# A change to a kernel

A Trainium2 kernel in raw Bass. Each change is traced through the code before it is run; then its result is given, and at the end why.

## The inputs

From the reference program:

~~~python
D_MODEL = 1024
BATCH = 1
SEQ = 256
DEPTH = 2
NORM_EPS = 1e-6
D_FF = 2816
FFN_RES_SCALE = 0.5
A_HEADS = 8
A_HEAD_DIM = 64
A_PATTERNS = ((128, 1), (512, 4), (2048, 16))
A_BLOCK = 128
B_HEADS = 4
B_HEAD_DIM = 128
B_CONV = 4
B_CHUNK = 64
C_D_INNER = 2 * D_MODEL
C_HEAD_DIM = 64
C_HEADS = C_D_INNER // C_HEAD_DIM
C_GROUPS = 4
C_STATE = 128
C_CONV = 4
C_CHUNK = 64
A_WIDTH = A_HEADS * A_HEAD_DIM
B_WIDTH = B_HEADS * B_HEAD_DIM
EVEN_IN = 3 * A_WIDTH + 4 * B_WIDTH + 2 * B_HEADS
C_XBC = C_D_INNER + 2 * C_GROUPS * C_STATE
ODD_IN = C_D_INNER + C_XBC + C_HEADS
N_EVEN = (DEPTH + 1) // 2
N_ODD = DEPTH // 2
CTX_LEN = 256
GRID_W = 64
N_MIXERS = 3
DA_HEADS = 8
DA_HEAD_DIM = 64
DA_V_DIM = 2 * DA_HEAD_DIM
ROPE_F = DA_HEAD_DIM // 4
ROPE_THETA = 10000.0
Q_BLOCK = 128
FN_GROUPS = 8
FN_GROUP_DIM = D_MODEL // FN_GROUPS
HY_ORDER = 2
HY_EMB = 33
HY_BANDS = (HY_EMB - 1) // 2
HY_FILTER_HIDDEN = 64
HY_SIN_FREQ = 1.0
HY_FAST_DECAY = 0.3
HY_SLOW_DECAY = 1.5
TOP_K = 2
def setup_inputs(seed=0):
    out = dict(first_inputs(seed))
    for name, value in second_inputs(seed + 1).items():
        if name != "x":
            out[name + "_2"] = value
    return out
def setup_inputs(seed=0):
    import zlib
    import numpy as np
    out = dict(_drawn_inputs(seed))
    spreads = {}
    factors = {'odd_conv_b': 3.726,
     'ada_b_2': 2.765,
     'norm1_g_2': 8.0,
     'norm2_g_2': 7.253,
     'attn_lq1_2': 64.0,
     'attn_lk1_2': 64.0,
     'attn_lq2_2': 5.387,
     'attn_lk2_2': 4.903,
     'attn_subln_g_2': 8.0,
     'fnet_b_o_2': 59.048,
     'final_g_2': 8.131}
    for name, (base, spread) in spreads.items():
        noise = np.random.default_rng([zlib.crc32(name.encode()), seed]).standard_normal(out[name].shape)
        drawn = base * np.exp(spread * noise) if base else spread * noise
        out[name] = jnp.asarray(drawn.astype(out[name].dtype))
    for name, factor in factors.items():
        out[name] = (out[name] * factor).astype(out[name].dtype)
    return out
~~~

## The kernel

This version passes the check below. Parts that the changes do not touch are left out, as marked.

~~~python
from contextlib import ExitStack
import concourse.bass as bass
from concourse import mybir
F32 = mybir.dt.float32
F32R = mybir.dt.float32r
I32 = mybir.dt.int32
U32 = mybir.dt.uint32
ALU = mybir.AluOpType
ACT = mybir.ActivationFunctionType
AX_X = mybir.AxisListType.X
P = 128
TOKENS = 256
TB = TOKENS // P
DM = 1024
DC = DM // P
BANK = 512
# ... lines 17 to 80 left out
def bc_mid(ap, m):
    return ap.unsqueeze(1).to_broadcast([ap.shape[0], m, ap.shape[1]])
# ... lines 83 to 119 left out
def build_block_kernel(nc, t, const, out):
    ctx = ExitStack()
    with ctx:
# ... lines 123 to 153 left out
        identr = sb("identr", [P, P], F32R)
        negr = sb("negr", [P, P], F32R)
# ... lines 156 to 159 left out
        ps = ctx.enter_context(nc.psum_tensor("ps", [P, 8, BANK], F32))
# ... lines 161 to 318 left out
        def plan_up(w, n0, width, split=True):
# ... lines 320 to 335 left out
        def quarter(base, i):
            return scr[:, base + BANK * i:base + BANK * (i + 1)].rearrange("p (c n) -> p c n", c=4)
# ... lines 338 to 383 left out
        def o_slot(chunk):
            return (chunk + 8) % 16
# ... lines 386 to 482 left out
        def _(sp):
# ... lines 484 to 488 left out
            def first_load():
                src, chunks, width, _ = slots[0]
# ... lines 491 to 495 left out
            def load(s):
                src, chunks, width, _ = slots[s]
# ... lines 498 to 544 left out
        def _(pool):
# ... lines 546 to 612 left out
            for blocks in [rows_in[b:b + 2] for b in range(1, MAX_BLOCKS - 1, 2)] + [rows_in[MAX_BLOCKS - 1:]] + [
                    rows_out[b:b + 2] for b in range(N_EXPERTS - 2, MAX_BLOCKS, 2)]:
                flat = blocks.rearrange("b p n -> (b p n)").rearrange("(q j n) -> q j n", q=P, n=BANK)
                pool.dma_start(flat, bc_mid(zeros, flat.shape[1])).then_inc(rows_moved, 16)
# ... lines 617 to 644 left out
            step(pool.tensor_tensor(p_big, p_big, bc_mid(p_shift, TB), ALU.mult))
            step(pool.tensor_tensor(p_big, p_big, bc_mid(iota[:, P:P + 8], TB), ALU.add))
# ... lines 647 to 699 left out
        def granule(s, j):
            _, chunks, width, _ = slots[s]
# ... lines 702 to 707 left out
        def _(act):
# ... lines 709 to 806 left out
            def y_high(tb, base, bank, scale, shift):
# ... lines 808 to 814 left out
                act.activation(act_hi[:, base:base + 4, t], lat_y[:, 0:4, t], ACT.Copy).then_inc(ahi_done, 1)
                act.wait_ge(xt_done, n(xt_done))
                act.activation(act_hi[:, base + 4:base + 8, t], lat_y[:, 4:8, t], ACT.Copy).then_inc(ahi_done, 1)
# ... lines 818 to 850 left out
            def gated(ff, tbs=TB, beside=None, scaled=False, led=False):
                s = steps(ff)
                def hidden(i):
# ... lines 854 to 856 left out
                    base = 8 + 4 * (i % 2)
                    act.activation(act_hi[:, base:base + c, 0:tbs * P], src, ACT.Copy).then_inc(hhi_done, 1)
                for i, (_, width) in enumerate(s):
# ... lines 860 to 887 left out
            def even():
                base = gp[0] - 4
                ends = [4, 8, 12, 14, 18, 22, 26, 30]
                def out(k):
                    j = EV_ORDER[k]
                    act.wait_ge(gran_used, base + ends[k])
# ... lines 894 to 1028 left out
            def odd():
                base = gp[0] - 4
                ends = [4, 8, 10, 14, 18, 22, 26, 30, 34, 38, 42]
                def out(k):
                    j = OD_ORDER[k]
                    act.wait_ge(gran_used, base + ends[k])
# ... lines 1035 to 1090 left out
                def y_high(g, i, bank):
                    act.wait_ge(og_t, n(og_t))
                    for c in range(2):
                        chunk = 4 * g + 2 * i + c
                        ins = act.activation(act_hi[:, o_slot(chunk), :], ps[:, bank, c * TOKENS:(c + 1) * TOKENS], ACT.Copy,
                                             scale=colv[:, V_OON + chunk:V_OON + chunk + 1])
# ... lines 1097 to 1195 left out
            def diff_attention():
                base = gp[0] - 4
                def out(j, dst, bank, tbs, scale=1.0):
                    act.wait_ge(gran_used, base + 4 * (j + 1))
# ... lines 1200 to 1338 left out
        def _(dve):
# ... lines 1340 to 1410 left out
            def y_low(tb, base):
                t = slice(tb * P, (tb + 1) * P)
                for k in (0, 4):
                    dve.wait_ge(ahi_done, n(ahi_done))
                    dve.tensor_tensor(act_lo[:, base + k:base + k + 4, t], lat_y[:, k:k + 4, t],
                                      act_hi[:, base + k:base + k + 4, t].bitcast(F32), ALU.subtract).then_inc(alo_done, 1)
# ... lines 1417 to 1426 left out
            def add_post(tb, factor):
                dve.wait_ge(bt_done, n(bt_done))
                link(dve.reciprocal(rstd[:, tb:tb + 1], rt[:, tb:tb + 1]))
                for k in range(2):
                    cols = slice(k * BANK, (k + 1) * BANK)
                    dve.scalar_tensor_tensor(xn[:, tb, cols], ps[:, 2 * tb + k, :], rstd[:, tb:tb + 1], wbc[:, cols],
                                             ALU.mult, ALU.mult).then_inc(dve_link, 1)
                for k in range(2):
                    cols = slice(k * BANK, (k + 1) * BANK)
                    dve.wait_ge(dve_link, n(dve_link))
                    dve.scalar_tensor_tensor(h[:, tb, cols], xn[:, tb, cols], factor, h[:, tb, cols],
# ... lines 1438 to 1463 left out
            def gated(ff, tbs=TB, beside=None, scaled=False, sums=None, windows=None, row=False, led=False):
                s = steps(ff)
                def hidden(i):
# ... lines 1467 to 1469 left out
                    base = 8 + 4 * (i % 2)
                    dve.tensor_tensor(act_lo[:, base:base + c, 0:tbs * P], src,
                                      act_hi[:, base:base + c, 0:tbs * P].bitcast(F32), ALU.subtract).then_inc(hlo_done, 1)
                for i, (_, width) in enumerate(s):
# ... lines 1474 to 1536 left out
            def row_diag(col, dst=sg):
                dve.tensor_tensor(dst[:].rearrange("p (c n) -> p c n", c=DC), bc_mid(ident, DC), bc(col, P),
# ... lines 1539 to 1578 left out
            def even():
# ... lines 1580 to 1612 left out
                def off(T, level):
                    dve.tensor_tensor(d_off[T][level % 2], d_A[T], bc_mid(lev[:, level, :], 4), ALU.mult).then_inc(dl_off, 1)
# ... lines 1615 to 1624 left out
                softplus_in(two(w8(1)), two(w8(7)), e_ba[:, :, 4:8], bc_mid(m_dtb4, TB))
# ... lines 1626 to 1632 left out
                dve.scalar_tensor_tensor(two(w8(1)), two(w8(1)), -1.0, bc_mid(w8(11, 4), TB), ALU.mult, ALU.mult).then_inc(dl_g, 1)
# ... lines 1634 to 1637 left out
                dve.tensor_tensor(sz, sz, bc_mid(hnw, 8), ALU.mult)
# ... lines 1639 to 1655 left out
                for T in range(TB):
                    dve.tensor_tensor(d_A[T], bc_mid(tri, 4), bc(col(1, T), P), ALU.mult).then_inc(dl_lg, 1)
# ... lines 1658 to 1666 left out
                for T in range(TB):
# ... lines 1668 to 1671 left out
                    link(dve.tensor_tensor(d_Y[T], d_A[T], bc_mid(lev[:, 0, :], 4), ALU.mult))
                    dve.tensor_tensor(d_XT[T], bc_mid(ident, 4), d_Y[T], ALU.subtract).then_inc(dl_xt, 1)
# ... lines 1674 to 1721 left out
            def odd():
# ... lines 1723 to 1739 left out
                def weighted_x(g):
                    cols = slice(g * BANK, (g + 1) * BANK)
                    dve.wait_ge(o_tc, n(o_tc))
                    link(dve.tensor_tensor(eight(o_xdt[:, 0, :]), eight(o_x[:, 0, cols]), bc(of(T_DT, 0, g), C_DIM), ALU.mult))
                    dve.tensor_tensor(eight(o_xd), eight(o_xdt[:, 0, :]), bc(of(T_EDEC, 0, g), C_DIM), ALU.mult)
                    dve.tensor_tensor(eight(o_xdt[:, 1, :]), eight(o_x[:, 1, cols]), bc(of(T_DT, 1, g), C_DIM), ALU.mult).then_inc(og_x, 1)
                def segment(q):
# ... lines 1747 to 1751 left out
                    dve.tensor_tensor(seg, seg, bc_mid(o_cb[:, T * P:T * P + P], 4), ALU.mult).then_inc(og_m, 1)
# ... lines 1753 to 1759 left out
                def gate(g, T):
                    cols = slice(g * BANK, (g + 1) * BANK)
                    x = o_x[:, T, cols]
# ... lines 1763 to 1768 left out
                    dve.tensor_tensor(o_z[:, T, cols], o_z[:, T, cols], x, ALU.mult).then_inc(og_yz, 1)
# ... lines 1770 to 1772 left out
                def y_low(g, i, bank):
                    dve.wait_ge(og_hi, n(og_hi))
                    for c in range(2):
                        chunk = 4 * g + 2 * i + c
                        ins = dve.scalar_tensor_tensor(act_lo[:, o_slot(chunk), :], ps[:, bank, c * TOKENS:(c + 1) * TOKENS],
                                                       colv[:, V_OON + chunk:V_OON + chunk + 1], act_hi[:, o_slot(chunk), :].bitcast(F32),
# ... lines 1779 to 1787 left out
                softplus_in(two(T_X), two(T_ABS), two(T_X), bc_mid(m_dtb, TB))
# ... lines 1789 to 1794 left out
                dve.scalar_tensor_tensor(two(T_A), two(T_DT), -1.0, bc_mid(work[:, 0:32], TB), ALU.mult, ALU.mult)
                for k in range(2):
                    ins = dve.scalar_tensor_tensor(decays_twice[:, 64 * k:64 * k + 64].rearrange("p (b n) -> p b n", b=TB),
                                                   two(T_DT), -1.0, bc_mid(work[:, 0:32], TB), ALU.mult, ALU.mult)
# ... lines 1799 to 1888 left out
            def add_half(tb, bank, half=None):
                cols = slice(0, DM) if half is None else slice(BANK * half, BANK * half + BANK)
                link(dve.tensor_tensor(xn[:, tb, cols], banks(bank + 2 * tb, 2)[:, cols], wbc[:, cols], ALU.mult))
                return dve.tensor_tensor(h[:, tb, cols], h[:, tb, cols], xn[:, tb, cols], ALU.add)
# ... lines 1893 to 1953 left out
            def fourier():
# ... lines 1955 to 1974 left out
                for k in range(2):
                    dve.wait_ge(ft_c, 4 * k + 4)
                    first = f_z[:, 4 * k:4 * k + 4, 0]
                    dve.tensor_tensor(first, first, f_b16[:, 4 * k:4 * k + 4], ALU.add).then_inc(ft_w, 1)
# ... lines 1979 to 1993 left out
            def experts():
# ... lines 1995 to 2012 left out
                def best(value, oh):
                    link(dve.tensor_reduce(value, r_lg, AX_X, ALU.max))
                    link(dve.tensor_tensor(r_tmp, r_lg, bc(value, 8), ALU.is_ge))
                    link(dve.tensor_tensor(r_tmp, r_tmp, bc_mid(r_rev, TB), ALU.mult))
                    link(dve.tensor_reduce(r_g1, r_tmp, AX_X, ALU.max))
                    link(dve.tensor_tensor(oh, bc_mid(r_rev, TB), bc(r_g1, 8), ALU.is_equal))
# ... lines 2019 to 2027 left out
                def gather_half(k):
                    dve.wait_ge(mo_x, n(mo_x))
                    for c in range(4):
                        cols = slice(c * P, (c + 1) * P)
                        ins = dve.tensor_scalar(mo_xe[k][:, cols], ps[:, 5 + 2 * k, cols],
# ... lines 2033 to 2084 left out
                def moved_and_fetched(i):
                    if i == GATHERED_AT - 1:
                        dve.wait_ge(ro_act, 5)
                        fetched(0)
                    if i == GATHERED_AT:
                        fetched_scaled(0)
                    moved(i)
                    if i == FF_STEPS - 1:
                        fetched_added(0)
                        fetched(1)
                    if i == FF_STEPS:
                        fetched_scaled(1)
                        fetched_added(1)
                last = dve.value_load(eid[0:1, 12:13], min_val=N_EXPERTS - 1, max_val=N_EXPERTS + MAX_EXTRA - 1)
                first_gran, first_ahead, first_at = gp[0], ahead[0], dict(n.at)
                with dve.Fori(0, last) as b:
                    start_blocks(n, b)
                    gated(FF2, 1, moved)
                    lo_ahead(2)
                    end_blocks(n)
                gp[0], ahead[0], n.at = first_gran, first_ahead, first_at
                start_blocks(n, last)
                gated(FF2, 1, moved_and_fetched)
                lo_ahead(2)
                n.block = None
                dve.wait_ge(ctx_in, 48)
                dve.wait_ge(mo_end, n(mo_end))
                for nh in range(2):
                    cols = slice(nh * BANK, (nh + 1) * BANK)
                    dve.tensor_tensor(mo_ye[:, cols], ps[:, nh, :], wbc[:, cols], ALU.mult).then_inc(mo_end_y, 1)
                for nh in range(2):
                    cols = slice(nh * BANK, (nh + 1) * BANK)
                    for tb in range(TB):
                        dve.wait_ge(mo_end_c, n(mo_end_c))
                        ins = dve.tensor_tensor(h[:, tb, cols], h[:, tb, cols], ps[:, LAST_BANK[nh][tb], :], ALU.add)
                        if nh:
                            ins.then_inc(h_ready, 1)
                for tb in range(TB):
                    link(half_rstd(tb))
                    dve.scalar_tensor_tensor(xn[:, tb, :], h[:, tb, :], rstd[:, tb:tb + 1], fin_g, ALU.mult, ALU.mult).then_inc(fin, 1)
            dve.memset(xt[:, 0:P + BANK], 0.0)
            dve.memset(epsc[:], EPS).then_inc(rows_c, 1)
            dve.wait_ge(rows_t, 1)
            dve.tensor_copy(colv[:, V_NW:V_NW + 96], ps[:, 0, 0:96]).then_inc(rows_c, 1)
            dve.wait_ge(rows_c, 2)
            start(nw(0, 0))
            gated(FF1, scaled=True)
            dve.wait_ge(rows_t, 2)
            dve.tensor_copy(colv[:, 0:ROWS_A], ps[:, 4, 0:ROWS_A])
            dve.tensor_copy(colv[:, P:P + 96], ps[:, 4, P:P + 96])
            dve.tensor_copy(colv[:, V_ADAB:V_ADAB + 96], ps[:, 4, 256:352])
            dve.tensor_copy(identr[:], ident)
            dve.tensor_copy(negr[:], neg)
            dve.tensor_copy(colv[:, V_N1:V_N1 + 32], ps[:, 4, 352:384]).then_inc(rows_c, 1)
            boundary(0.5, nw(0, 2), 0)
            even()
            boundary(1.0, nw(0, 4), 0)
            gated(FF1, scaled=True, sums=0, windows=SUMS_FIRST)
            boundary(0.5, nw(1, 0), 0)
            gated(FF1, scaled=True, sums=0, windows=SUMS_SECOND)
            mod_columns(0)
            at_sum[0], credit[0] = 0, 0
            boundary(0.5, nw(1, 2), 4)
            odd()
            boundary(1.0, nw(1, 4), 0)
            gated(FF1, scaled=True, beside=context, windows=CTX_WINDOWS)
            to_attention(0.5)
            diff_attention()
            to_dense()
            row_diag(modv[:, MOD_G2:MOD_G2 + 8], rowd)
            gated(FF2, sums=1, windows=SUMS_DENSE, row=True, led=True)
            fourier()
            experts()
        @block.tensor
        def _(pe):
            n = Count()
            gp = [0]
            def three(out_ap, chunk, cols, g, o, width, start, stop):
                hi, lo = act_hi[:, chunk, cols], act_lo[:, chunk, cols]
                whi, wlo = w_hi[:, g % SPLITS, o:o + width], w_lo[:, g % SPLITS, o:o + width]
# ... lines 2165 to 2170 stand in the diff
                for g in range(gp[0], gp[0] + k):
                    c, width, _ = granule(g // 2, g % 2)
                    pe.wait_ge(lo_done, n.gran(g + 1))
                    for i in range(c):
# ... lines 2175 to 2181 stand in the diff
                    if between:
                        between(g - gp[0])
                gp[0] += k
            def h_transposes(tb, half, bank, first=False):
                if not first:
                    pe.wait_ge(hh_done, n(hh_done))
                for i in range(4):
                    c = 4 * half + i
                    ins = pe.transpose(ps[:, bank + i // 2, (i % 2) * P:(i % 2 + 1) * P], h[:, tb, c * P:(c + 1) * P], ident)
                ins.then_inc(ht_done, 1)
            def lead(bank, first=False):
                for tb in range(TB):
                    for k in range(4):
                        g = gp[0] + k
                        c, width, _ = granule(g // 2, g % 2)
                        pe.wait_ge(lo_done, g + 1)
                        pe.wait_ge(nlo_done, n(nlo_done))
                        for i in range(c):
                            ins = three(ps[:, bank + tb, 0:width], 2 * k + i, slice(tb * P, tb * P + P), g, i * width, width,
                                        k == 0 and i == 0, k == 3 and i == 1)
                        if tb:
                            ins.then_inc(gran_used, 1)
# ... lines 2204 to 2211 stand in the diff
                    g = gp[0] + i
                    pe.wait_ge(lo_done, n.gran(g + 1))
                    if alo and i % 2 == 0:
                        pe.wait_ge(alo_done, n(alo_done))
                    if ready is not None and i % 2 == 0:
                        pe.wait_ge(ready, n(ready))
                    for tb in range(tbs):
                        for nh in range(2):
                            ins = three(ps[:, bank + 2 * tb + nh, :], chunk, slice(tb * P, tb * P + P), g, nh * BANK, BANK,
                                        first and i == 0, final and i == len(chunks) - 1)
                    ins.then_inc(gran_used, 1)
                gp[0] += len(chunks)
            def tail(chunks, free=None, act_low=None, bank=0, beside=None):
                for tb in range(TB):
                    if act_low:
                        pe.wait_ge(*act_low[tb])
                    for k, chunk in enumerate(chunks):
                        g = gp[0] + k
                        pe.wait_ge(lo_done, g + 1)
                        for nh in range(2):
                            ins = three(ps[:, bank + 2 * tb + nh, :], chunk, slice(tb * P, tb * P + P), g, nh * BANK, BANK, False, k == 3)
                        if tb:
                            ins.then_inc(gran_used, 1)
                        elif k == 3:
                            ins.then_inc(br_done, 1)
                        if tb and k >= 2 and free is not None:
                            h_transposes(0, k - 2, free if k == 3 else 6)
                        if tb and beside is not None:
                            beside(k)
                gp[0] += 4
            def turn_half(tb, bank):
                pe.wait_ge(xn_done, n(xn_done))
                for c in range(DC):
                    ins = pe.transpose(ps[:, bank + c // 4, (c % 4) * P:(c % 4 + 1) * P], xn[:, tb, c * P:(c + 1) * P], ident)
                    if c % 4 == 3:
                        ins.then_inc(tp_done, 1)
            def to_attention():
                for k in range(4):
                    g = gp[0] + k
                    c, width, _ = granule(g // 2, g % 2)
                    pe.wait_ge(lo_done, g + 1)
                    pe.wait_ge(alo_done, n(alo_done))
                    for i in range(c):
                        for tb in range(TB):
                            three(ps[:, 4 + tb, 0:width], 2 * k + i, slice(tb * P, tb * P + P), g, i * width, width,
                                  k == 0 and i == 0, k == 3 and i == 1)
                    if k == 0:
                        turn_half(0, 0)
                    if k == 2:
                        turn_half(1, 2)
                for tb in range(TB):
                    lead_half(tb, 8, 6)
                gp[0] += 4
            def lead_half(tb, base, bank, beside=None):
                for k in range(4):
                    g = gp[0] + k
                    c, width, _ = granule(g // 2, g % 2)
                    pe.wait_ge(lo_done, g + 1)
                    if k % 2 == 0:
                        pe.wait_ge(alo_done, n(alo_done))
                    for i in range(c):
                        ins = three(ps[:, bank + tb, 0:width], base + 2 * k + i, slice(tb * P, tb * P + P), g, i * width, width,
                                    k == 0 and i == 0, k == 3 and i == 1)
                    if tb:
                        ins.then_inc(gran_used, 1)
                    if beside:
# ... lines 2278 to 2283 stand in the diff
            def gated(ff, tbs=TB, beside=None, scaled=False, closing=None, sums=None, windows=None, row=False, ready=None, led=False):
                s = steps(ff)
                last = len(s) - 1
                blocks = [slice(tb * P, tb * P + P) for tb in range(tbs)]
                def hidden(i):
                    c = s[i][1] // P
                    pe.wait_ge(hid_done, n(hid_done))
                    for k in range(c):
                        for tb in range(tbs):
                            o = (k * tbs + tb) * P
                            ins = pe.transpose(banks(6, tbs)[:, o:o + P], hp[:, tb * BANK + k * P:tb * BANK + k * P + P], ident)
                    ins.then_inc(hid_t, 1)
                def chunks(i):
                    return [8 + 4 * (i % 2) + k for k in range(s[i][1] // P)]
                late = not row
                def first_hidden(k):
                    if k == 0:
                        hidden(0)
                for i, (_, width) in enumerate(s):
                    per = grans(width)
                    if i:
                        pe.wait_ge(silu_done, n(silu_done))
                    if windows and i - 1 in windows:
                        pe.wait_ge(mod_red, n(mod_red))
                    if row and i == 1:
                        pe.wait_ge(row_read, n(row_read))
                    if i or not (scaled or led):
                        up(per, [(0, b, 4 + k) for k, b in enumerate(blocks)], first_hidden if late and i == 1 else None,
                           ready=None if i else ready)
                    if i:
                        pe.wait_ge(hlo_done, n(hlo_done))
                    up(per, [(0, b, 6 + k) for k, b in enumerate(blocks)])
                    if beside:
                        beside(i)
                    if row and i == 0:
                        pe.wait_ge(silu_done, n.last(silu_done) + 1)
                        row_broadcast(rowd, 4)
                    if windows and i in windows:
                        turn_context(windows[i]) if sums is None else turn_sums(sums, windows[i])
                    if i < last:
                        if i:
                            down(chunks(i - 1), i == 1, tbs=tbs)
                        if i or not late:
                            hidden(i)
                n(silu_done)
                if windows and last in windows:
                    n(mod_red)
                early = 1 if tbs == TB else 2
                rest = chunks(last - 1) + chunks(last)
                down(rest[0:early], tbs=tbs)
                hidden(last)
                if tbs == TB:
                    if closing:
                        closing()
                    down(rest[early:-4])
                    pe.wait_ge(hlo_done, n(hlo_done))
                    return rest[-4:]
                down(rest[early:4], tbs=tbs)
                pe.wait_ge(hlo_done, n(hlo_done))
                down(rest[4:], final=True, tbs=tbs)
            def row_broadcast(src=sg, bank=6):
                pe.wait_ge(diag_done, n(diag_done))
                for i in range(2):
                    ins = pe.matmul(ps[:, bank + i, :], ones, src[:, i * BANK:(i + 1) * BANK], start=True, stop=True)
                ins.then_inc(bc_ready, 1)
            def even():
                blocks = [slice(tb * P, tb * P + P) for tb in range(TB)]
                def project(k):
                    up(4 if k != 3 else 2, [(0, b, 4 + 2 * (k % 2) + i) for i, b in enumerate(blocks)])
                def to_convolve(f):
                    for i in range(2):
                        for c in (2 * i, 2 * i + 1):
                            for tb in range(TB):
                                o = (c % 2) * TOKENS + tb * P
                                ins = pe.transpose(ps[:, 2 * (f % 2) + i, o:o + P], e_raw[:, f, tb, c * P:(c + 1) * P], ident)
                        ins.then_inc(cv_tp, 1)
                def each(bank, fn):
                    for i in range(B_HEADS):
                        ins = fn(i, ps[:, bank, i * P:(i + 1) * P])
                    return ins
# ... lines 2364 to 2394 left out
                def decays(T, bank):
                    pe.wait_ge(dl_lg, n(dl_lg))
                    pe.matmul(ps[:, bank, :], identr[:], bc_mid(negr[:], 4), start=True, stop=False)
# ... lines 2398 to 2522 left out
            def odd():
# ... lines 2524 to 2543 left out
                def rows(g, q, bank):
                    T, m = q // 2, q % 2
                    pe.wait_ge(og_la, 1)
                    pe.matmul(ps[:, bank, :], identr[:], bc_mid(negr[:], 4), start=True, stop=False)
# ... lines 2548 to 2577 left out
                def half_down(chunks, tb, skip=0):
                    for k, chunk in enumerate(chunks):
                        g = gp[0] + skip + k
                        pe.wait_ge(lo_done, g + 1)
                        for nh in range(2):
                            ins = three(ps[:, 2 * tb + nh, :], chunk, slice(tb * P, tb * P + P), g, nh * BANK, BANK,
# ... lines 2584 to 2808 left out
                weigh(units - 1)
                turn_o(6)
                out_chunk(0)
                out_chunk(1)
                turn_o(7)
                out_chunk(2)
                out_chunk(3)
                row_broadcast()
                n(row_read)
                pe.wait_ge(alo_done, n(alo_done, 8))
                tail(range(4, 8))
            def fourier():
                for tb in range(TB):
                    pe.wait_ge(ft_w, tb + 1)
                    if tb:
                        row_broadcast(rowd, 0)
                    for c in range(DC):
                        ins = pe.matmul(ps[:, 4 + c // 2, (c % 2) * TOKENS:(c % 2 + 1) * TOKENS], h[:, tb, c * P:(c + 1) * P], f_w[:, tb, :],
                                        start=tb == 0 and c % 2 == 0, stop=tb == TB - 1 and c % 2 == 1)
                        if tb and c % 2:
                            ins.then_inc(ft_x, 1)
                pe.wait_ge(row_read, n(row_read))
                for g in range(8):
                    if g % 4 == 0:
                        pe.wait_ge(ft_w, TB + g // 4 + 1)
                    out_g, z = ps[:, g // 2, (g % 2) * TOKENS:(g % 2 + 1) * TOKENS], f_z[:, g, :]
                    pe.matmul(out_g[:, 0:P + 1], f_g[:, 0, :], z[:, 0:P + 1], start=g % 2 == 0, stop=False)
                    pe.matmul(out_g[:, P + 1:TOKENS], f_g[:, 0, :], z[:, P - 1:0:-1], start=False, stop=False)
                    pe.matmul(out_g[:, 1:P], f_g[:, 1, :], z[:, P + 1:TOKENS], start=False, stop=False)
                    ins = pe.matmul(out_g[:, P + 1:TOKENS], f_g[:, 2, :], z[:, TOKENS - 1:P:-1], start=False, stop=g % 2 == 1)
                    if g % 2:
                        ins.then_inc(ft_x, 1)
                down(range(4), True, bank=4, ready=ft_lo)
                pe.wait_ge(ft_lo, n(ft_lo, 2))
                pe.matmul(ps[:, 2, 0:64], ones, r_wb.rearrange("p c e -> p (c e)"), start=True, stop=True)
                def turn(k):
                    if k == 2:
                        pe.wait_ge(h_first, 3)
                        for c in range(DC):
                            ins = pe.transpose(ps[:, c // 4, (c % 4) * P:(c % 4 + 1) * P], h[:, 0, c * P:(c + 1) * P], ident)
                        ins.then_inc(ro_pe, 1)
                tail(range(4, 8), bank=4, beside=turn)
            def experts():
                def logits(tb, k):
                    for c in range(4 * k, 4 * k + 4):
                        ins = pe.matmul(ps[:, 0, 8 * tb:8 * tb + 8], xt[:, tb * DM + c * P:tb * DM + c * P + P], r_wa[:, c, :],
                                        start=c == 0, stop=c == DC - 1)
                    return ins
                pe.wait_ge(ro_act, 1)
                logits(0, 0)
                logits(0, 1)
                for k in range(2):
                    pe.wait_ge(*((h_ready, 3) if k else (h_first, 4)))
                    for c in range(4):
                        at = (4 * k + c) * P
                        ins = pe.transpose(ps[:, 2 + k, c * P:(c + 1) * P], h[:, 1, at:at + P], ident)
                    ins.then_inc(ro_pe, 1)
                for k in range(2):
                    pe.wait_ge(ro_dve, k + 2)
                    ins = logits(1, k)
                ins.then_inc(mo_lg, 1)
                row_broadcast(sg, 2)
                pe.wait_ge(mo_sel, n(mo_sel))
                s0, s1 = r_q[:, R_SEL, :], r_q[:, R_SEL + 1, :]
                pe.matmul(ps[:, 0, 16:24], strict, s0, start=True, stop=True)
                pe.matmul(ps[:, 0, 24:32], ones, s0, start=True, stop=False)
                pe.matmul(ps[:, 0, 24:32], strict, s1, start=False, stop=True)
                pe.matmul(ps[:, 0, 32:40], ones, s0, start=True, stop=False)
                pe.matmul(ps[:, 0, 32:40], ones, s1, start=False, stop=True).then_inc(mo_lg, 1)
                def gather():
                    pe.wait_ge(mo_link, n(mo_link))
                    for k in range(2):
                        for c in range(4):
                            for tb in range(TB):
                                ins = pe.matmul(ps[:, 5 + 2 * k, c * P:(c + 1) * P], xn[:, tb, (4 * k + c) * P:(4 * k + c + 1) * P],
                                                mo_P[:, tb, :], start=tb == 0, stop=tb == TB - 1)
                        ins.then_inc(mo_x, 1)
                def turn_rows():
                    for k in range(2):
                        for c in range(4):
# ... lines 2889 to 2894 stand in the diff
                n_blocks = pe.value_load(eid[0:1, 11:12], min_val=N_EXPERTS, max_val=N_EXPERTS + MAX_EXTRA)
                with pe.Fori(0, n_blocks) as b:
                    start_blocks(n, b)
                    def beside(i):
                        if i == EVICT_AT:
                            pe.wait_ge(mo_y, n(mo_y))
                        if i == GATHER_AT:
                            pe.wait_ge(rows_io, b * 16 + 16)
                            pe.wait_ge(mo_xc, b * 2 + 2)
                            n(mo_x, 2)
                            turn_rows()
                    gated(FF2, 1, beside, ready=mo_xl)
                    end_blocks(n)
                pe.wait_ge(mo_p, n(mo_p))
                for tb in range(TB):
                    ins = pe.transpose(ps[:, 3, tb * P:(tb + 1) * P], mo_PG[:, tb, :], ident)
                ins.then_inc(mo_end, 1)
                pe.wait_ge(mo_ptc, n(mo_ptc))
                for nh in range(2):
                    pe.wait_ge(mo_end_y, n(mo_end_y))
                    for tb in range(TB):
                        pe.matmul(ps[:, LAST_BANK[nh][tb], :], mo_PT[:, tb, :], mo_ye[:, nh * BANK:(nh + 1) * BANK],
                                  start=True, stop=True).then_inc(mo_end_c, 1)
            pe.wait_ge(rows_c, 1)
            for _ in range(3):
                pe.matmul(ps[:, 3, :], xt[:, 0:P], xt[:, P:P + BANK], start=True, stop=True)
            pe.wait_ge(boot, BOOT)
            pe.transpose(ps[:, 0, 0:96], scr[0:96, 2 * P:3 * P], ident[0:96, 0:96]).then_inc(rows_t, 1)
            def more_rows():
                pe.wait_ge(boot_later, 16 * LATER)
                pe.transpose(ps[:, 4, 0:ROWS_A], scr[0:ROWS_A, 0:P], ident[0:ROWS_A, 0:ROWS_A])
                pe.transpose(ps[:, 4, P:P + 96], scr[0:96, P:2 * P], ident[0:96, 0:96])
                pe.transpose(ps[:, 4, 256:384], scr[:, 3 * P:4 * P], ident).then_inc(rows_t, 1)
            pe.wait_ge(rows_c, 2)
            h_transposes(0, 0, 6, True)
            h_transposes(0, 1, 0, True)
            lead(4, True)
            tail(gated(FF1, scaled=True, closing=more_rows), 0)
            lead(4)
            chunks, act_low = even()
            tail(chunks, 0, act_low)
            lead(4)
            tail(gated(FF1, scaled=True, sums=0, windows=SUMS_FIRST), 0)
            lead(4)
            tail(gated(FF1, scaled=True, sums=0, windows=SUMS_SECOND), 4)
            lead(0)
            chunks, act_low = odd()
            tail(chunks, 0, act_low)
            lead(4)
            tail(gated(FF1, scaled=True, windows=CTX_WINDOWS))
            to_attention()
            diff_attention()
            to_dense()
            tail(gated(FF2, sums=1, windows=SUMS_DENSE, row=True, led=True))
            fourier()
            experts()
_INS = ["x", "norm_w", "ffn_w_gate", "ffn_w_up", "ffn_w_down", "even_w_in", "even_conv_w", "even_a_log",
        "even_dt_bias", "even_head_norm_w", "even_w_out", "odd_w_in", "odd_conv_w", "odd_conv_b", "odd_dt_bias",
        "odd_a_log", "odd_d_skip", "odd_out_norm_w", "odd_w_out", "c_2", "ctx_2", "c_ctx_2", "ada_w_2", "ada_b_2",
        "norm1_g_2", "norm2_g_2", "attn_w_qkv_2", "attn_lq1_2", "attn_lk1_2", "attn_lq2_2", "attn_lk2_2",
        "attn_subln_g_2", "attn_w_o_2", "fnet_w_o_2", "fnet_b_o_2", "ff_w1_2", "ff_w3_2", "ff_w2_2",
        "moe_router_2", "moe_w1_2", "moe_w3_2", "moe_w2_2", "final_g_2"]
def kernel(**inputs):
    import numpy as _np
    import concourse.bacc as _bacc
    from concourse.bass_utils import run_bass_kernel_spmd as _run
    nc = _bacc.Bacc("TRN2", target_bir_lowering=False, num_devices=1, dynamic_dma_scratch_size=1024)
    arrays, args = {}, {}
    for name in _INS:
        a = _np.ascontiguousarray(inputs[name])
        arrays[f"in_{name}"] = a
        args[name] = nc.dram_tensor(f"in_{name}", a.shape, mybir.dt.from_np(a.dtype), kind="ExternalInput").ap()
    c = host_constants()
    arrays["constants"] = c
    const = nc.dram_tensor("constants", c.shape, F32, kind="ExternalInput").ap()
    out = nc.dram_tensor("out", (1, TOKENS, DM), F32, kind="ExternalOutput").ap()
    build_block_kernel(nc, args, const, out)
    r = _run(nc, [arrays], core_ids=[0])
    return r.results[0]["out"]
~~~

## The check

Each version is built for the chip and then run in the instruction-level simulator with its race detector on. The run must end, and the outputs must be finite and agree with the reference within bounds. A version can fail by a data race, a semaphore race, a deadlock, NaN or inf, wrong values, a read of memory that it has not written, or a refusal by the build. The simulator fills memory that was never written with NaN and refuses most reads of bytes that still belong to an earlier tile. The race detector takes semaphore waits and drains, with what follows from them, as order. Queue order serves between TensorE's matmuls and transposes, except in the row-tile case below; on another engine it does not order a compute instruction's write after an earlier compute instruction's read, whatever the distance. It also counts as data races, when nothing orders them, two engines on one PSUM bank and 32-partition quadrant, reads included; two matmuls from different row tiles of one tiling mode into one bank and quadrant; and two Pool instructions in which different Q7 cores both read or both write the same 16 partitions, the cores being counted from each operand's start partition. A wait on an engine's compute instruction covers its earlier compute instructions. Most reads of SBUF or PSUM bytes last written under another tensor's name are refused, padding included.

## Change 1, to the kernel above

~~~diff
--- before.py
+++ after.py
@@ -2165,6 +2165,9 @@
                 pe.matmul(out_ap, hi, whi, start=start, stop=False)
                 pe.matmul(out_ap, lo, whi, start=False, stop=False)
                 return pe.matmul(out_ap, hi, wlo, start=False, stop=stop)
+            def idle_products(bank, k):
+                for _ in range(k):
+                    pe.matmul(ps[:, bank, :], identr[:], bc_mid(negr[:], 4), start=True, stop=True)
             def up(k, outs, between=None, ready=None):
                 last = sum(granule(g // 2, 0)[0] for g in range(gp[0], gp[0] + k))
                 chunk = 0
@@ -2175,7 +2178,8 @@
                         if ready is not None and chunk % 4 == 0:
                             pe.wait_ge(ready, n(ready))
                         for base, cols, bank in outs:
-                            ins = three(ps[:, bank, 0:width], base + chunk, cols, g, i * width, width,
+                            streamed = max(width, BANK // 2)
+                            ins = three(ps[:, bank, 0:streamed], base + chunk, cols, g, i * width, streamed,
                                         chunk == 0, chunk == last - 1)
                         chunk += 1
                     ins.then_inc(gran_used, 1)
@@ -2204,8 +2208,12 @@
                         if tb == 0 and k == 1:
                             if first:
                                 pe.wait_ge(boot_rest, 32)
+                            if not first:
+                                idle_products(bank + 1, 3)
                             h_transposes(1, 0, 6, first)
                             h_transposes(1, 1, 2, first)
+                            if not first:
+                                idle_products(bank + 1, 6)
                 gp[0] += 4
             def down(chunks, first=False, final=False, tbs=TB, alo=False, bank=0, ready=None):
                 for i, chunk in enumerate(chunks):
@@ -2278,6 +2286,7 @@
                         beside(k)
             def to_dense():
                 turn_half(0, 6)
+                idle_products(4, 10)
                 lead_half(0, 0, 4, lambda k: turn_half(1, 0) if k == 1 else None)
                 lead_half(1, 0, 4)
                 gp[0] += 4
@@ -2889,6 +2898,7 @@
                             at = (4 * k + c) * P
                             ins = pe.transpose(ps[:, 5 + 2 * k, c * P:(c + 1) * P], mo_rows[:, at:at + P], ident)
                         ins.then_inc(mo_x, 1)
+                idle_products(6, 5)
                 pe.wait_ge(ro_act, 3)
                 gather()
                 pe.wait_ge(mo_ids, n(mo_ids))
~~~

### Trace

1. Hunks in order.
 - (a) New `idle_products(bank, k)`: k matmuls of `identr` by `bc_mid(negr[:], 4)` into `ps[:, bank, :]`, 512 columns, start and stop true.
 - (b) `up`: output and weight slice widen to `streamed = max(width, 256)`.
 - (c) `lead`, tb 0, k 1, not first: 3 idle products before and 6 after the tb 1 transposes, in bank+1.
 - (d) `to_dense`: 10 products in bank 4 after `turn_half(0, 6)`.
 - (e) `experts`: 5 products in bank 6, before `pe.wait_ge(ro_act, 3)`.
 - No semaphore count changes.

2. Legality of (a). The operands match `pe.matmul(ps[:, bank, :], identr[:], bc_mid(negr[:], 4), ...)` in `decays`: F32R tensors, 4*128 = 512 columns, 2 KiB, one bank. The Trainium skill's PSUM page sets 512 fp32 as the limit per matmul, so the size fits.

3. Who writes `identr` and `negr` before the first idle read? DVE copies both after `rows_t` 2, ahead of `boundary(0.5, nw(0, 2), 0)`. The first `lead(4, True)` skips the products. The next lead follows a tail whose `h_transposes(0, ...)` wait `hh_done`, for h of that boundary. `add_post` puts the h write on DVE, later than the copies. The read is ordered if `hh_done` follows that write; its increment is in left-out lines.

4. Widths in (b). For 512 and 256 nothing changes. The feed-forward width 2816 gives 5*512 + 256. Narrow pieces: EVEN_IN leaves 8 columns, ODD_IN leaves 32, two granules each (`up(4 if k != 3 else 2`, ends 12 to 14 and 8 to 10). Eight chunks over two granules make c = 4. Last slice, width 8: 24 to 280. Width 32: 96 to 352. A full granule holds 1024 (`down` slices two BANKs), so both stay inside.

5. Are columns past c*width written? Slot g % SPLITS carried full granules from the first feed-forward onward, and PE has already consumed them under `lo_done`. The values are finite weights under the same tensor names. The next overwrite of the slot should wait for `gran_used`, which `up` still increments on the last matmul of the granule. The producer's wait is left out.

6. PSUM side of (b). In even, k = 3 targets banks 4+2*1+i = 6 and 7. Columns 8 to 255 gain junk sums; columns 0 to 7 keep the same products. The first matmul has start true and already cleared the whole bank's bits, and the widened one sets its own. Even's `to_convolve` uses banks 0 to 3. Whether odd keeps live data beyond column 32 in its target bank stands in left-out lines.

7. `lead(4)`, bank 5. The preceding tail accumulates in banks 0 to 3, and its tb 0 transposes go to 6, 7 and 0, 1. tb 1 transposes go to 6, 7 and 2, 3. Bank 5 last held gate products; `hlo_done` before the tail covers their readers. `more_rows` touches bank 4 only. The real tb 1 group in bank 5 begins later with start true, so the junk is overwritten.

8. `lead(0)`, bank 1. The preceding tail left branch tb 0 in banks 0 and 1. DVE reads bank 1 in `add_post` for h tb 0 half 1, and PE passed the `hh_done` wait for that half before transposing it to banks 4 and 5. The idle write comes after it. Transposed data sits in 6, 7, 4, 5 and then 2, 3; bank 1 is disjoint.

9. (d), bank 4. Before it PE waited `alo_done` with `n(alo_done, 8)` at the end of `diff_attention`, then `xn_done` in `turn_half(0, 6)`. Attention results feeding those low parts were read by then. The closing tail used banks 0 to 3 and the broadcast 6 and 7. The real group in bank 4 starts afresh. No later reader of bank 4 is visible.

10. (e), bank 6. `fourier`'s tail with bank=4 put tb 1, half 0 in bank 6. Its reader is `add_half`, which reads PSUM into xn and then adds into h. PE transposed `h[:, 1, 0:512]` after `(h_first, 4)`, so that read is done. Router work uses bank 0 and banks 2, 3; `gather` writes 5 and 7. Does `ro_act` 3 guard an ACT access to bank 6? The ACT lines are left out; `gather` also reads xn, so the wait may serve that. Nothing printed places ACT in bank 6.

11. Weighing. Every printed access closes; the new matmuls are complete groups that later starts overwrite. The riskiest is bank 6 ahead of `ro_act`, closed as far as printed by `pe.wait_ge(*((h_ready, 3) if k else (h_first, 4)))`. Next is the 32-column piece in odd. The forecast is a pass, with a bank race as the main alternative.

Verdict before the run: it passes the check (chance of passing: 73 in 100).

### Result

The version passed the check. It also gave the right result on a Trainium2 chip.

## Why change 1 passed

A near version failed with a data race:

~~~text
PsumBankConflict: PSUM bank conflict (core 0): Activation READ(ps) and the earlier PE WRITE(ps) both use PSUM bank 7, partitions 0-31, and nothing orders them: the earlier instruction is PE instruction #944 and engine Activation is only synchronized with PE instructions through #934.
Prior Instruction I-9252 :  PE Matmult out=[dt.float32@ps_set+3584:[[4096, 128], [1, 512]]] in=[dt.float32r@negr_set:[[128, 128], [0, 4], [1, 128]], dt.float32r@identr_set:[[128, 128], [1, 128]]] start_tensor_calc=True stop_tensor_calc=True tile_size=(128, 128) tile_position=(0, 0) 
[cut]
~~~

From that version to this one:

~~~diff
--- before.py
+++ after.py
@@ -2210,9 +2210,9 @@
                                 pe.wait_ge(boot_rest, 32)
                             if not first:
-                                idle_products(7, 3)
+                                idle_products(bank + 1, 3)
                             h_transposes(1, 0, 6, first)
                             h_transposes(1, 1, 2, first)
                             if not first:
-                                idle_products(7, 6)
+                                idle_products(bank + 1, 6)
                 gp[0] += 4
             def down(chunks, first=False, final=False, tbs=TB, alo=False, bank=0, ready=None):
~~~

The riskiest place is `lead`, where the discarded products run while ACT and DVE still handle the transposed `h`. `h_transposes(1, 0, 6, first)` writes banks 6 and 7, and `h_transposes(1, 1, 2, first)` writes 2 and 3. No PE wait for a reader of bank 7 stands between them and the six products.

`idle_products(bank + 1, 6)` aims at bank 5, or bank 1 in `lead(0)`. That is the tb 1 accumulator, whose real group starts later on the same PE queue with `k == 0 and i == 0` and overwrites the junk.

The near version wrote `idle_products(7, 6)`. Its message names a PE Matmult of `identr` and `negr` at `ps_set+3584`; 3584 = 7*512, so bank 7. An Activation read of bank 7 was synchronized only through PE #934, while the product was #944. The second batch is likely the one, since `ht_done` fires on the transposes before it; the message does not name the batch. A full-bank start product there could also replace the transposed values before ACT reads them.

The rule that two engines may not meet in one bank and quadrant unordered comes from the message and from the Trainium skill's PSUM page.

The trace in hindsight. Steps 7 and 8 decided it: they place the products in banks 5 and 1, apart from the transposes in 6, 7, 2, 3.

Step 7 is false in "Bank 5 last held gate products": four non-first `lead(4)` calls exist, and two of them follow `even()` and `odd()`, not `gated`. There the last use of bank 5 and its readers are in left-out lines.

Steps 3, 5, 6, 9 and 10 rested partly on left-out lines: `hh_done`'s increment, the slot producer's wait, odd's bank contents, attention's use of bank 4, and ACT's use of bank 6. The pass settles these for the checker; the separate chip run gave right results.

To carry over. When discarded matmuls are added to keep TensorE busy, check that their target bank has no pending reader on another engine, including readers of transposes just issued, and that its next real group begins with start true.
